# Two-layer trunk: gated FFNs, recurrent and pooling mixer, cross-attention, final norm

A Trainium2 kernel in Tile, and a series of changes to it. Each change is traced through the code, then its result is given.

Each layer runs an FFN, a mixer, cross-attention and a second FFN on a residual kept transposed in `xT`. Float32 operands are split into a high and a low part, and `mm3` adds three TensorE products into one PSUM tile; most FFN columns instead use a seven-product 2×2 block scheme in `Pairs`. `Weights` streams weights from HBM, loading and splitting a few entries ahead of their use, mostly into the 38 slots of tag "s". `Norm` squares the residual while `project` still produces it, and `tick` turns the sum into a row of inverse roots between matmuls. Tracked data dependencies, slot releases, `issue_after` and `keep_in_program_order` order the engines.

## The inputs

The reference program's inputs, by name, type and shape:

~~~text
x: float32 [1, 512, 1024]
mem: float32 [1, 256, 1024]
ffn1_norm: float32 [2, 1024]
ffn1_w1: float32 [2, 1024, 2816]
ffn1_w3: float32 [2, 1024, 2816]
ffn1_w2: float32 [2, 2816, 1024]
mix_norm: float32 [2, 1024]
w_in: float32 [2, 1024, 2560]
lb_logits: float32 [2, 512]
hgrn_norm: float32 [2, 512]
pool_w: float32 [2, 4, 128, 128]
pool_scale: float32 [2, 512]
w_out: float32 [2, 1024, 1024]
xa_norm: float32 [2, 1024]
mem_norm: float32 [2, 1024]
xa_wq: float32 [2, 1024, 1024]
xa_wkv: float32 [2, 1024, 2048]
xa_wo: float32 [2, 1024, 1024]
ffn2_norm: float32 [2, 1024]
ffn2_w1: float32 [2, 1024, 2816]
ffn2_w3: float32 [2, 1024, 2816]
ffn2_w2: float32 [2, 2816, 1024]
final_norm: float32 [1024]
~~~

## The kernel

This version passes the check below. Parts that the changes do not touch are left out, as marked.

~~~python
from contextlib import ExitStack, nullcontext
import concourse.bass as bass
import concourse.tile as tile
from concourse import mybir
from concourse._compat import with_exitstack
F32 = mybir.dt.float32
F32R = mybir.dt.float32r
I32 = mybir.dt.int32
AF = mybir.ActivationFunctionType
ALU = mybir.AluOpType
AX = mybir.AxisListType
P = 128
D = 1024
T = 512
M = 256
L = 2
NK = D // P
NT = T // P
DA = 512
H = 4
FF = 2816
NJ = FF // P
EPS = 1e-6
XH = 4
XSCALE = 256.0 ** -0.5
SLOTS = 38
PLAIN = (6, 4, 4, 4)
PARTS = ((0, 8), (8, 16), (16, 22))
VECS = {"ffn1_norm": 8, "mix_norm": 8, "xa_norm": 8, "mem_norm": 8, "ffn2_norm": 8,
        "hgrn_norm": 4, "pool_scale": 4, "lb_logits": 4}
MASKS = (1, 2, 4, 8, 16, 32)
VROW = {}
NV = 0
for _name, _n in VECS.items():
    VROW[_name] = NV
    NV += L * _n
@with_exitstack
def trunk_kernel(ctx: ExitStack, tc: tile.TileContext, ap: dict, out: bass.AP):
    nc = tc.nc
    pe, act, dve, pool = nc.tensor, nc.scalar, nc.vector, nc.gpsimd
    const = ctx.enter_context(tc.tile_pool(name="const", bufs=1))
    sp = ctx.enter_context(tc.tile_pool(name="sp", bufs=SLOTS))
    tp = ctx.enter_context(tc.tile_pool(name="tp", bufs=2))
    sm = ctx.enter_context(tc.tile_pool(name="sm", bufs=3))
    pacc = ctx.enter_context(tc.tile_pool(name="pacc", bufs=4, space=bass.MemoryType.PSUM))
    pp = ctx.enter_context(tc.tile_pool(name="pp", bufs=4, space=bass.MemoryType.PSUM))
    def acc_tile():
        return pacc.tile([P, 512], F32, tag="acc", name="acc")
    def ps_tile():
        return pp.tile([P, 512], F32, tag="ps", name="ps")
    def h_pair():
        t = s_tile([P, 2, 512], F32R, "h")
        return t[:, 0], t[:, 1]
    def s_tile(shape, dt, name):
        return sp.tile(shape, dt, tag="s", name=name)
    def split(hi, lo, src, scale=None):
        if scale is None:
            act.copy(hi, src)
            dve.tensor_tensor(lo, src, hi.bitcast(F32), op=ALU.subtract)
        else:
            act.activation(hi, src, AF.Copy, scale=scale)
            dve.scalar_tensor_tensor(lo, src, scale, hi.bitcast(F32), op0=ALU.mult, op1=ALU.subtract)
    pinned = []
    def mm3(o, a, b, start, stop, more=False):
        pe.matmul(o, a[0], b[0], start=start, stop=False, skip_group_check=more)
        pe.matmul(o, a[0], b[1], start=False, stop=False, skip_group_check=more)
        pe.matmul(o, a[1], b[0], start=False, stop=stop, skip_group_check=more)
    class Weights:
        SPLIT, LOAD, DEEP = 5, 7, 8
        def __init__(self):
            self.src, self.raw, self.hl, self.at, self.todo = [], {}, {}, 0, []
            self.deep = {}
            self.late, self.kept = [], False
        def cols(self, w, c):
            self.src.append((w[c], NK, P))
        def block(self, c1, c2):
            self.src.append((c1, c2))
        def rows(self, w, k, n, lo, hi):
            self.src.append((w.rearrange("(k p) d -> p k d", p=P)[:, k:k + n, lo:hi], n, hi - lo))
        def project(self, w, nk, order=None):
            for half in range(2):
                for g in groups(nk, order):
                    self.rows(w, g[0], len(g), half * 512, (half + 1) * 512)
        def ahead(self, i, n):
            m = 0
            while i < len(self.src) and m < n:
                yield i
                m += 2 if len(self.src[i]) == 2 else 1
                i += 1
        def start(self, n, back):
            s = len(self.src)
            for i in range(s - back, s + n):
                self.deep[i] = min(self.DEEP, s + n - i)
        def load(self, i):
            if i in self.raw or i in self.hl:
                return
            if len(self.src[i]) == 2:
                c1, c2 = self.src[i]
                s1, t1 = s_tile([P, NK, P], F32, "wsum"), s_tile([P, NK, P], F32, "raw")
                t2 = tp.tile([P, 512], F32, tag="sq", name="raw", bufs=4).rearrange("p (a b) -> p a b", b=P)
                nc.sync.dma_start(s1[:, :4], c1[:, :4])
                nc.sync.dma_start(s1[:, 4:], c2[:, :4])
                nc.sync.dma_start(t1, c1)
                tc.keep_in_program_order(nc.sync.dma_start(t2, c2[:, 4:]))
                nc.gpsimd.dma_start(s1, c2, accum_op=ALU.add)
                self.raw[i] = [t.rearrange("p a b -> p (a b)") for t in (t1, t2, s1)]
                return
            src, a, b = self.src[i]
            t = s_tile([P, 1024], F32, "raw")
            tv = t[:, :a * b].rearrange("p (a b) -> p a b", b=b)
            nc.sync.dma_start(tv, src)
            self.raw[i] = t
        def cut(self, i):
            if i in self.hl:
                return
            self.load(i)
            raw = self.raw.pop(i)
            if len(self.src[i]) == 2:
                r1, a22, s1 = raw
                halves = lambda t: (t[:, :512], t[:, 512:])
                a11, a12 = halves(r1)
                pair = lambda: (s_tile([P, 1024], F32R, "whi"), s_tile([P, 1024], F32R, "wlo"))
                s2 = s_tile([P, 1024], F32, "wsum")
                parts = []
                def summed():
                    self.keep(dve.tensor_tensor(s2[:, :512], s1[:, 512:], a11, op=ALU.add))
                    self.keep(dve.tensor_tensor(s2[:, 512:], s2[:, :512], a12, op=ALU.add))
                plain = len(self.src[i - 2]) == 3 and self.src[i - 2][1] == NK
                if not plain:
                    summed()
                    yield
                for src in (r1, s2, s1):
                    hi, lo = pair()
                    yield from self.halves(hi, lo, src)
                    parts += zip(halves(hi), halves(lo))
                    if plain and src is r1:
                        summed()
                        yield
                self.hl[i] = w = dict(zip(("a11", "a12", "q", "f", "c1", "s1"),
                                          [tuple(x.rearrange("p (a b) -> p a b", b=P) for x in p) for p in parts]))
                def rest():
                    t = s_tile([P, 2, 512], F32R, "w22")
                    w["a22"] = tuple(t[:, e].rearrange("p (a b) -> p a b", b=P) for e in range(2))
                    yield from self.halves(t[:, 0], t[:, 1], a22)
                w["rest"] = rest()
                return
            _, a, b = self.src[i]
            hi, lo = s_tile([P, 1024], F32R, "whi"), s_tile([P, 1024], F32R, "wlo")
            n = a * b
            yield from self.halves(hi[:, :n], lo[:, :n], raw[:, :n])
            self.hl[i] = tuple(t[:, :n].rearrange("p (a b) -> p a b", b=b) for t in (hi, lo))
        def halves(self, hi, lo, src):
            self.keep(act.copy(hi, src))
            yield
            self.keep(dve.tensor_tensor(lo, src, hi.bitcast(F32), op=ALU.subtract))
            yield
        def keep(self, ins):
            return tc.keep_in_program_order(ins) if self.kept else ins
        def step(self):
            while self.todo:
                if next(self.todo[0], self) is self:
                    self.todo.pop(0)
                else:
                    return
        def quarter(self, i, c, what):
            src, a, b = self.src[i]
            if i not in self.raw:
                self.raw[i] = s_tile([P, 1024], F32, "raw")
                self.hl[i] = tuple(s_tile([P, NK, P], F32R, x) for x in ("whi", "wlo"))
            t = self.raw[i].rearrange("p (a b) -> p a b", b=b)[:, 2 * c:2 * c + 2]
            if what == "load":
                nc.sync.dma_start(t, src[:, 2 * c:2 * c + 2])
            else:
                hi, lo = self.hl[i]
                split(hi[:, 2 * c:2 * c + 2], lo[:, 2 * c:2 * c + 2], t)
                if c == 3:
                    self.raw.pop(i)
        def next(self):
            i = self.at
            self.at += 1
            while self.todo:
                self.step()
            block = len(self.src[i]) == 2
            near = any(len(x) == 2 for x in self.src[i:i + 4])
            end = i >= len(self.src) - 9
            final = end and len(self.src[min(i + 1, len(self.src) - 1)]) != 2
            ahead = [*self.ahead(i, max((6 if final else 4 if block else 3) if near else self.SPLIT, self.deep.get(i, 0)))]
            for j in ahead:
                if j not in self.hl:
                    self.todo.append(self.cut(j))
                    if not block or j == i:
                        while self.todo:
                            self.step()
            for j in self.ahead(i, 5 if end else max(self.LOAD, self.deep.get(i, 0) + 2)):
                self.load(j)
            return self.hl.pop(i)
    def groups(nk, order=None):
        order = list(order or range(nk))
        return [order[i:i + 2] for i in range(0, nk, 2)]
    wts = Weights()
    STEPS = (3, 4, 7, 8, 11, 12, 15, 20, 25, 30, 35, 40, 45)
    MIX_OUT = [6, 7, 4, 5, 0, 1, 2, 3]
    POOL_ORDER = [3, 2, 1, 0]
    for l in range(L):
        for w1, w3, w2 in (("ffn1_w1", "ffn1_w3", "ffn1_w2"), ("ffn2_w1", "ffn2_w3", "ffn2_w2")):
            if len(wts.src):
                wts.start(2 * PLAIN[2 * l + (w1 == "ffn2_w1")], 6 if w1 == "ffn2_w1" else -2)
            for lo, hi in PARTS:
                for j in range(lo, hi):
                    if j < PLAIN[2 * l + (w1 == "ffn2_w1")]:
                        wts.cols(ap[w1][l], j)
                        wts.cols(ap[w3][l], j)
                    else:
                        wts.block(ap[w1][l][j], ap[w3][l][j])
                if hi == NJ and w1 == "ffn2_w1" and l == L - 1:
                    for k in range(lo, hi):
                        wts.rows(ap[w2][l], k, 1, 0, D)
# ... lines 218 to 234 left out
    xall = const.tile([P, NK, T], F32, name="xall")
    xT = [xall[:, d] for d in range(NK)]
    vec = const.tile([P, VROW["lb_logits"]], F32, name="vec")
    nc.scalar.dma_start(xall[:, :1], ap["x"][:, :1])
    late = VROW["lb_logits"]
    nc.sync.dma_start(vec[:, :late], ap["vec"][:, :late])
    BEGIN = (("w", 0, 0), ("w", 1, 0), ("x", 1, 2), ("w", 2, 0), ("w", 3, 0), ("x", 2, 3), *[("w", i, 1) for i in range(4)],
             ("x", 3, 4), ("x", 4, 6), *[("w", i, 2) for i in range(4)], ("x", 6, 8), *[("w", i, 3) for i in range(4)])
# ... lines 243 to 247 left out
    logits = const.tile([P, NV - late], F32, name="logits")
    nc.sync.dma_start(logits, ap["vec"][:, late:])
    fixed = const.tile([P, P + 16 + 64 * len(MASKS)], F32, name="fixed")
    nc.sync.dma_start(fixed, ap["fixed"])
# ... lines 252 to 256 left out
    ones = const.tile([P, P], F32, name="ones")
    pool.memset(ones, 1.0)
    ones_r = const.tile([P, P], F32R, name="ones_r")
    act.copy(ones_r, ones)
    nhalf = const.tile([P, 4], F32, name="nhalf")
    pool.memset(nhalf, -0.5)
    def vcol(name, l, i):
        c = VROW[name] + VECS[name] * l + i
        return vec[:, c:c + 1]
    lbt = const.tile([P, L, H], F32, name="lbt")
    olb = const.tile([P, L, H], F32, name="olb")
    def lower_bounds():
        lg = [logits[:, l * H:(l + 1) * H] for l in range(L)]
        lmx = sm.tile([P, H], F32, tag="lmx", name="lmx", bufs=1)
        le = sm.tile([P, L, H], F32, tag="le", name="le", bufs=1)
        lsum = sm.tile([P, H], F32, tag="lsum", name="lsum", bufs=1)
# ... lines 273 to 284 left out
    memr = const.tile([P, M], F32, name="memr")
    def prepare_mem():
# ... lines 287 to 290 left out
        mss = sm.tile([P, 2], F32, tag="mss", name="mss", bufs=1)
        for i in range(2):
            act.activation(mr[i], mr[i], AF.Square, accum_out=mss[:, i:i + 1])
        mrs = sm.tile([P, 2], F32, tag="mrs", name="mrs", bufs=1)
# ... lines 295 to 300 left out
    def col_rsqrt(sq, inv, tag, tile=acc_tile):
        ps = tile()
        for i in range(NT):
            last = pe.matmul(ps[:, i:i + 1], sq[:, i * P:(i + 1) * P], ones[:, 0:1], start=True, stop=True)
        v = sm.tile([P, NT], F32, tag="v", name="v")
        dve.tensor_scalar(v, ps[:, :NT], inv, EPS, op0=ALU.mult, op1=ALU.add)
        col = sm.tile([P, NT], F32, tag=tag, name=tag)
        pool.tensor_tensor(col, v, nhalf, op=ALU.pow)
        return col, last
    def diagonals(col, n=NT):
        dg = s_tile([P, 2, NT, P], F32R, "dg")
        hl = sm.tile([P, 2, NT], F32R, tag="chl", name="chl")
        dve.tensor_copy(hl[:, 0, :n], col)
        dve.tensor_tensor(hl[:, 1, :n], col, hl[:, 0, :n].bitcast(F32), op=ALU.subtract)
        eye = ident.rearrange("p (o t) -> p o t", o=1).broadcast_to([P, n, P])
        for c in range(2):
            on = hl[:, c, :n].bitcast(F32).rearrange("p (n o) -> p n o", o=1).broadcast_to([P, n, P])
            dve.tensor_tensor(dg[:, c, :n], eye, on, op=ALU.mult)
        return dg
    def col_to_row(dg, n=NT, tile=acc_tile):
        pr = tile()
        for c in range(2):
            last = pe.matmul(pr[:, :n * P], ones_r, dg[:, c, :n].rearrange("p a b -> p (a b)"), start=c == 0, stop=c == 1)
        return pr, last
    class Norm:
        def __init__(self, gain, l, row=True, late=2, rest=2, far=4, pin=False):
            self.gain, self.l, self.row, self.late, self.rest, self.FAR, self.pin = gain, l, row, late, rest, far, pin
            self.h = [None] * NK
            self.sq = self.far = None
            self.n = 0
            self.ticks = 0
            self.waiting = []
            self.r = self.col = None
        def add(self, d):
            self.part(d)
            for e in range(self.FAR) if d == 0 else (d,) if d >= self.FAR else ():
                self.square(e)
        def part(self, d):
            hi, lo = h_pair()
            split(hi, lo, xT[d], scale=vcol(self.gain, self.l, d))
            self.h[d] = (hi, lo)
        def square(self, d):
            if self.n == 0 < self.FAR:
                self.far = s = s_tile([P, T], F32, "far")
            else:
                tag, bufs = ("up", 3) if self.n > self.FAR > 0 else ("sq", 4)
                s = tp.tile([P, T], F32, tag=tag, name="sq", bufs=bufs)
            act.activation(s, xT[d], AF.Square)
            if 0 < self.n < self.FAR:
                nc.gpsimd.dma_start(self.far, s, accum_op=ALU.add)
            elif self.n == self.FAR:
                self.sq = s
            elif self.n > self.FAR:
                dve.tensor_tensor(self.sq, self.sq, s, op=ALU.add)
                if self.far is not None and self.n == NK - 1:
                    dve.tensor_tensor(self.sq, self.sq, self.far, op=ALU.add)
            self.n += 1
        def tick(self):
            self.ticks += 1
            last = None
            if self.ticks == self.late:
                self.col, last = col_rsqrt(self.sq, 1.0 / D, "rcol", ps_tile if self.pin else acc_tile)
                if self.row:
                    self.dg = diagonals(self.col)
            if self.ticks == self.late + self.rest and self.row:
                pr, last = col_to_row(self.dg)
                self.r = tp.tile([P, T], F32, tag="rrow", name="rrow", bufs=1)
                act.copy(self.r, pr)
                for fn in self.waiting:
                    fn()
            return last if self.pin else None
        def then(self, fn):
            if self.r is None:
                self.waiting.append(fn)
            else:
                fn()
    def project(nk, parts, f, after, order=None, tiles=(ps_tile, acc_tile), between=()):
        gs = groups(nk, order)
        between = list(between)
        late = []
        for half in range(2):
            accs = [tiles[half]() for _ in range(4)]
            for gi, g in enumerate(gs):
                whl = wts.next()
                n = len(g)
                last = gi == len(gs) - 1
                todo = [(c, e) for e in range(n) for c in range(4)]
                if last:
                    todo = [(c, e) for c in range(4) for e in range(n)]
                for c, e in todo:
                    a = (whl[0][:, e, c * P:(c + 1) * P], whl[1][:, e, c * P:(c + 1) * P])
                    mm3(accs[c], a, parts[g[e]], start=gi == 0 and e == 0, stop=last and e == n - 1)
                    if last and e == n - 1:
                        d = half * 4 + c
                        dve.scalar_tensor_tensor(xT[d], accs[c], f, xT[d], op0=ALU.mult, op1=ALU.add)
                        if half:
                            after(d)
                        else:
                            late.append(d)
                if between:
                    between.pop(0)()
                if half:
                    for d in late[:2]:
                        after(d)
                    late = late[2:]
    def col_matmul(ps, parts, n=T, tick=None):
        whl = wts.next()
        pin = pinned.pop(0) if pinned else None
        for k in range(NK):
            with tc.issue_after(pin.ins) if pin else nullcontext():
                mm3(ps[:, :n], (whl[0][:, k, :], whl[1][:, k, :]), parts[k], start=k == 0, stop=k == NK - 1)
            pin = tick() if tick and k % 2 else None
            if pin:
                pinned[:] = [pin] * 2
    HT = T // 2
    class Pairs:
        def __init__(self, norm):
            self.norm = norm
            self.b = {f: [s_tile([P, 2, 2, HT], F32R, "bhl") for _ in range(2)]
                      for f in ("b11", "b21", "b22", "t1", "t2", "t3", "t4")}
            self.open = None
            self.first = True
        def operands(self):
            n = self.norm
            top, low = ([s_tile([P, 2, T], F32, x) for _ in range(2)] for x in ("top", "low"))
            def scaled(ts, d0):
                for e in range(d0 % 4, d0 % 4 + 2):
                    dve.scalar_tensor_tensor(ts[e // 2][:, e % 2], xT[d0 // 4 * 4 + e], vcol(n.gain, n.l, d0 // 4 * 4 + e), n.r,
                                             op0=ALU.mult, op1=ALU.mult)
            def part(ts, half):
                return [t[:, :, half * HT:(half + 1) * HT] for t in ts]
            def cut(f, ts):
                for b, t in zip(self.b[f], two(ts[0]) if len(ts) == 1 else ts):
                    split(b[:, 0], b[:, 1], t)
            def sums(fn, a, b):
                t = s_tile([P, 4, HT], F32, "bsum")
                for i in range(2):
                    fn(t[:, 2 * i:2 * i + 2], a[i], b[i])
                return t
            def less(o, a, b):
                dve.tensor_tensor(o, a, b, op=ALU.subtract)
            def both(o, a, b):
                dve.scalar_tensor_tensor(o, a, -1.0, b, op0=ALU.mult, op1=ALU.subtract)
# ... lines 444 to 447 left out
            yield
            b11, b12 = part(top, 0), part(top, 1)
            cut("b11", b11)
            yield
# ... lines 452 to 457 left out
            yield
            b21, b22 = part(low, 0), part(low, 1)
            t2 = sums(both, two(t1), b22)
            yield
# ... lines 462 to 474 left out
        def product(self, ps, w, a, b, start):
            a, b = w[a], self.b[b]
            for k in range(4):
                wts.keep(pe.matmul(ps.rearrange("p (c t) -> p c t", t=HT), a[0][:, k], b[k // 2][:, :, k % 2],
                                   start=start and k == 0, stop=False, skip_group_check=True))
            for k in range(4):
                wts.keep(pe.matmul(ps[:, :HT], a[1][:, k], b[k // 2][:, 0, k % 2], start=False, stop=k == 3, skip_group_check=True))
        def copy(self, ps, cols):
            t = tp.tile([P, HT], F32, tag="keep", name="keep", bufs=6)
            wts.keep(act.copy(t, ps[:, cols]))
            return t
        def sum(self, o, a, b):
            wts.keep(dve.tensor_tensor(o, a, b, op=ALU.add))
        def block(self, out):
            w = wts.next()
            last, self.open = self.open, None
            z, v = ps_tile(), ps_tile()
            x, y = acc_tile(), acc_tile()
            first, self.first = self.first, False
            wts.kept = not first
            near, far = slice(0, HT), slice(HT, T)
            def shared():
                self.product(v, w, "s1", "t1", True)
                t = self.copy(v, far)
                self.sum(t, v[:, near], t)
                return t
            self.product(z, w, "a11", "b11", True)
            wts.keep(act.copy(x, z))
            if last:
                self.silu(last)
            elif not first:
                for _ in w["rest"]:
                    pass
            if not first:
                wts.step(), wts.step()
            if last:
                self.low(last)
            else:
                p5 = shared()
            if not first:
                wts.step()
            if last:
                self.joined(last)
            self.product(z, w, "q", "t2", False)
            wts.keep(act.copy(y, z))
            if first:
                wts.kept = True
                for _ in w["rest"]:
                    pass
                wts.step(), wts.step()
            else:
                wts.step(), wts.step()
            if last:
                p5 = shared()
# ... lines 529 to 553 left out
        def silu(self, o):
            wts.keep(act.activation(o.gate, o.gate, AF.Silu))
        def low(self, o):
            self.product(o.z, o.w, "a22", "t4", False)
            o.t = self.copy(o.z, slice(HT, T))
        def joined(self, o):
            self.sum(o.up[:, :HT], o.z[:, :HT], o.t)
            wts.keep(dve.scalar_tensor_tensor(o.up, o.up, -1.0, o.gate, op0=ALU.mult, op1=ALU.mult))
        def close(self):
            if self.open:
                self.silu(self.open)
                self.low(self.open)
                self.joined(self.open)
                split(self.open.a[0], self.open.a[1], self.open.up)
            self.open = None
    class Column:
        def __init__(self, a):
            self.a = a
            self.gate = tp.tile([P, T], F32, tag="gate", name="gate", bufs=4)
            self.up = tp.tile([P, T], F32, tag="up", name="up", bufs=3)
    def ffn(norm, plain, after, start=None, between=None):
        pairs = operands = None
        def steps(n=-(-14 // (2 * plain - 2))):
            nonlocal pairs, operands
            if norm.r is None:
                return
            if pairs is None:
                pairs = Pairs(norm)
                operands = pairs.operands()
            for _ in range(n):
                next(operands, None)
        for lo, hi in PARTS:
            a = []
            for j in range(lo, hi):
                if j >= plain:
                    ahl = s_tile([P, 2, T], F32R, "ahl")
                    a.append((ahl[:, 0], ahl[:, 1]))
                    for _ in operands:
                        pass
                    pairs.block(Column(a[-1]))
                    continue
                if start and j < 2:
                    if j == 0:
                        first = start(norm)
                    p1, p3 = first[2 * j:2 * j + 2]
                else:
                    p1, p3 = ps_tile(), None
                    col_matmul(p1, norm.h, tick=norm.tick)
                t1 = tp.tile([P, T], F32, tag="gate", name="t1", bufs=4)
                def left(p1=p1, t1=t1):
                    dve.tensor_tensor(t1, p1, norm.r, op=ALU.mult)
                    act.activation(t1, t1, AF.Silu)
                norm.then(left)
                steps()
                if p3 is None:
                    p3 = ps_tile()
                    col_matmul(p3, norm.h, tick=norm.tick)
                t3 = tp.tile([P, T], F32, tag="up", name="t3", bufs=3)
                ahl = s_tile([P, 2, T], F32R, "ahl")
                def right(p3=p3, t1=t1, t3=t3, ahl=ahl):
                    dve.tensor_tensor(t3, p3, norm.r, op=ALU.mult)
                    dve.tensor_tensor(t3, t1, t3, op=ALU.mult)
                    split(ahl[:, 0], ahl[:, 1], t3)
                norm.then(right)
                a.append((ahl[:, 0], ahl[:, 1]))
                steps()
            pairs.close()
            if hi == NJ and after is None:
                return a
            project(hi - lo, a, 0.5, after if hi == NJ else (lambda d: None), tiles=(acc_tile, ps_tile),
                    between=[lambda: next(between, None)] * 8 if between and hi == NJ else ())
    def mix(l, norm, mem, after):
# ... lines 626 to 630 left out
        pwr, pw = tp.tile([P, T], F32, tag="sq", name="pwr", bufs=4).rearrange("p (g c) -> p g c", c=P), s_tile([P, 2, 4, P], F32R, "pw")
        nc.sync.dma_start(pwr, ap["pool_w"][l])
        split(pw[:, 0], pw[:, 1], pwr)
        for h in range(H):
            ps = ps_tile()
            col_matmul(ps, norm.h, tick=norm.tick)
            def forget(h=h, ps=ps):
                z = tp.tile([P, T], F32, tag="gate", name="z", bufs=4)
                sn = tp.tile([P, T], F32, tag="up", name="sn", bufs=3)
                dve.tensor_tensor(z, ps, norm.r, op=ALU.mult)
                act.activation(sn, z, AF.Sigmoid, scale=-1.0)
                act.activation(z, z, AF.Sigmoid)
                dve.tensor_scalar(f[h // 2][:, h % 2], z, olb[:, l, h:h + 1], lbt[:, l, h:h + 1], op0=ALU.mult, op1=ALU.add)
                dve.tensor_scalar(kg[h // 2][:, h % 2], sn, olb[:, l, h:h + 1], None, op0=ALU.mult)
# ... lines 645 to 652 left out
        def products(a, b):
            t = tp.tile([P, T], F32, tag="sq", name="qk", bufs=4)
            hl = s_tile([P, 2, T], F32R, "qkp")
            pool.tensor_tensor(t if len(a.shape) == 2 else t.rearrange("p (h n) -> p h n", h=2), a, b, op=ALU.mult)
            split(hl[:, 0], hl[:, 1], t)
            return hl
        def column_sums(ps, hl):
            for c in range(2):
                pe.matmul(ps, ones_r, hl[:, c], start=c == 0, stop=c == 1)
        def place(g, m, rows):
            o = atd[g].rearrange("p h i (b e j) -> p (h i) b e j", e=2, j=m)[:, :, :, 1, :]
            src = rows.rearrange("p (x b j) -> p x b j", x=2 * NT, j=m)
            mk = masks[m].rearrange("p (o b j) -> p o b j", o=1, j=m).broadcast_to([P, 2 * NT, 64 // m, m])
            dve.copy_predicated(o, mk, src)
        keys = [None, None]
        def first_halves(g, m):
            keys[g] = tp.tile([P, T], F32, tag="sq", name="keys", bufs=4)
            src = kg[g].rearrange("p h (b e j) -> p h b e j", e=2, j=m)[:, :, :, 0, :]
            if m > 4:
                act.copy(keys[g].rearrange("p (h b j) -> p h b j", h=2, j=m), src)
                return
            for hh in range(2):
                dst = keys[g][:, hh * HT:(hh + 1) * HT].rearrange("p (i j b) -> p i b j", i=NT, j=m)
                act.copy(dst, src[:, hh].rearrange("p (i b) j -> p i b j", i=NT))
# ... lines 677 to 707 left out
        def levels():
# ... lines 709 to 713 left out
            for m in (1, 2, 4, 8, 16, 32, 64):
# ... lines 715 to 729 left out
                for g in range(2):
# ... lines 731 to 746 left out
                    nt_ = s_tile([P, 2, nb], F32, "tot") if m == 1 else sm.tile([P, 2, nb], F32, tag=f"tot{m}", name="tot", bufs=2)
# ... lines 748 to 762 left out
        def turn(h):
            ps = ps_tile()
            for i in range(NT - 1):
                pe.transpose(ps[:, i * P:(i + 1) * P], kg[h // 2][:, h % 2, i * P:(i + 1) * P], ident)
            kt[h] = tp.tile([P, T], F32, tag="sq", name="kt", bufs=4)
            act.copy(kt[h][:, :(NT - 1) * P], ps[:, :(NT - 1) * P])
# ... lines 769 to 779 left out
        def recurrent():
            yield from levels()
            turn(0), turn(1), turn(2)
            yield
        lev = recurrent()
        at = 0
        def tick():
            nonlocal at
            at += 1
            if at in STEPS:
                next(lev)
# ... lines 791 to 813 left out
        for g in POOL_ORDER:
# ... lines 815 to 826 left out
            pt = tp.tile([P, T], F32, tag="gate" if g % 2 else "up", name="pt", bufs=4 if g % 2 else 3)
# ... lines 828 to 832 left out
        def ready(g):
            t = s_tile([P, 2, T], F32R, "pthl")
            split(t[:, 0], t[:, 1], pts[g])
            pts[g] = t
        def pooled(g):
            if g:
                ready(g - 1)
            ps = ps_tile()
            mm3(ps, (pw[:, 0, g], pw[:, 1, g]), (pts[g][:, 0], pts[g][:, 1]), start=True, stop=True)
            hi, lo = h_pair()
            split(hi, lo, ps, scale=vcol("pool_scale", l, g))
            parts[4 + g] = (hi, lo)
        o = [None] * H
        def read(h):
# ... lines 847 to 853 left out
            sq = tp.tile([P, T], F32, tag="sq", name="osq", bufs=4)
            act.activation(sq, ps, AF.Square)
            ss = sm.tile([P, NT], F32, tag="oss", name="oss")
            dve.reduce_sum(ss, sq.rearrange("p (i d) -> p i d", d=P), axis=AX.X)
            dve.tensor_scalar(ss, ss, 1.0 / P, EPS, op0=ALU.mult, op1=ALU.add)
            col = sm.tile([P, NT], F32, tag="ocol", name="ocol")
            pool.tensor_tensor(col, ss, nhalf, op=ALU.pow)
            o[h] = tp.tile([P, T], F32, tag="gate" if h % 2 else "up", name="o", bufs=4 if h % 2 else 3)
            dve.tensor_tensor(o[h].rearrange("p (i d) -> p i d", d=P), ps.rearrange("p (i d) -> p i d", d=P),
                              col.rearrange("p (i o) -> p i o", o=1).broadcast_to([P, NT, P]), op=ALU.mult)
        def emit(h):
            ps = ps_tile()
            for i in range(NT):
                pe.transpose(ps[:, i * P:(i + 1) * P], o[h][:, i * P:(i + 1) * P], ident)
            t = tp.tile([P, T], F32, tag="sq", name="og", bufs=4)
            dve.scalar_tensor_tensor(t, ps, vcol("hgrn_norm", l, h), sg[h // 2][:, h % 2], op0=ALU.mult, op1=ALU.mult)
            hi, lo = h_pair()
            split(hi, lo, t)
            parts[h] = (hi, lo)
# ... lines 873 to 889 left out
    def xattn(l, norm, mn, after):
        kT = []
        for c in range(NK):
# ... lines 893 to 900 left out
            kf = tp.tile([P, M], F32, tag="keep", name="kf", bufs=6)
# ... lines 902 to 914 left out
        sr = sm.tile([P, NT], F32, tag="sr", name="sr", bufs=2)
        dve.tensor_scalar(sr, norm.col, XSCALE, None, op0=ALU.mult)
        pr = []
        for i in range(NT):
            sl = slice(i * P, (i + 1) * P)
            pi = s_tile([P, XH, M], F32, "p")
            mx = sm.tile([P, XH], F32, tag="mx", name="mx")
            su = sm.tile([P, XH], F32, tag="su", name="su")
# ... lines 923 to 937 left out
            for h in range(XH):
                dve.tensor_scalar(pi[:, h], pi[:, h], su[:, h:h + 1], None, op0=ALU.mult)
            pr.append(pi)
        v = [(s_tile([P, D], F32R, "vh"), s_tile([P, D], F32R, "vl")) for _ in range(2)]
        accs = [acc_tile() for _ in range(4)]
# ... lines 943 to 955 left out
        def turn(h):
            pT[h] = []
            for mc in range(2):
                ps = ps_tile()
                for i in range(NT):
                    pe.transpose(ps[:, i * P:(i + 1) * P], pr[i][:, h, mc * P:(mc + 1) * P], ident)
                t = s_tile([P, 2, T], F32R, "pT")
                split(t[:, 0], t[:, 1], ps)
                pT[h].append((t[:, 0], t[:, 1]))
        def read(h):
            for dc in range(2):
                ps = acc_tile()
                cs = slice(h * 256 + dc * P, h * 256 + (dc + 1) * P)
                for mc in range(2):
                    mm3(ps, (v[mc][0][:, cs], v[mc][1][:, cs]), pT[h][mc], start=mc == 0, stop=mc == 1)
                hi, lo = h_pair()
                split(hi, lo, ps)
                parts.append((hi, lo))
        turn(0), turn(1), read(0), turn(2), read(1), turn(3), read(2), read(3)
        project(NK, parts, 1.0, after)
    def finish(a):
        n = len(a)
        gain = s_tile([P, D], F32, "gain")
        nc.scalar.dma_start(gain, ap["final_norm"].broadcast_to([P, D]))
        twice = s_tile([P, P], F32, "twice")
        y = [s_tile([P, D], F32, "y") for _ in range(NT)]
        ss = sm.tile([P, NT, 3], F32, tag="fss", name="fss", bufs=1)
        def turn(i):
            for hf in range(2):
                ps = ps_tile()
                m = 2 if i == NT - 1 and hf else 4
                for c in range(m):
                    pe.transpose(ps[:, c * P:(c + 1) * P], xT[hf * 4 + c][:, i * P:(i + 1) * P], ident)
                act.copy(y[i][:, hf * 512:hf * 512 + m * P], ps[:, :m * P])
        def add(i, at, ps, lo, hi):
            yi = y[i][:, lo:hi]
            dve.scalar_tensor_tensor(yi, ps, 0.5, yi, op0=ALU.mult, op1=ALU.add)
            sq = tp.tile([P, 512], F32, tag="sq", name="fsq", bufs=4)
            act.activation(sq[:, :hi - lo], yi, AF.Square, accum_out=ss[:, i, at:at + 1])
        def sums(i):
            v = sm.tile([P, 1], F32, tag="fv", name="fv", bufs=4)
            dve.tensor_tensor(v, ss[:, i, 0:1], ss[:, i, 1:2], op=ALU.add)
            dve.tensor_scalar(v, v, 1.0 / D, EPS, op0=ALU.mult, op1=ALU.add)
            return v
        def inverse(v, early=None):
            root = sm.tile([P, 4], F32, tag="froot", name="froot", bufs=4)
            s, r, e, t = (root[:, c:c + 1] for c in range(4))
            if early:
                act.activation(s, early[0], AF.Sqrt, bias=early[1])
            else:
                act.activation(s, v, AF.Sqrt)
            dve.reciprocal(r, s)
            dve.tensor_scalar(e, v, r, r, op0=ALU.mult, op1=ALU.mult)
            dve.scalar_tensor_tensor(t, e, -3.0, r, op0=ALU.add, op1=ALU.mult)
            return t
        def scale(i, v):
            y0, y1, sl = y[i][:, :512], y[i][:, 512:], slice(i * P, (i + 1) * P)
            col = inverse(v)
            dve.scalar_tensor_tensor(y0, y0, col, gain[:, :512], op0=ALU.mult, op1=ALU.mult)
            nc.scalar.dma_start(out[0, sl, :512], y0)
            dve.scalar_tensor_tensor(y1, y1, col, gain[:, 512:], op0=ALU.mult, op1=ALU.mult)
            nc.sync.dma_start(out[0, sl, 512:], y1)
        def last(i, v, ps):
            y0, y1, sl = y[i][:, :384], y[i][:, 384:], slice(i * P, (i + 1) * P)
            sq = tp.tile([P, 512], F32, tag="sq", name="fsq", bufs=4)
            full = sm.tile([P, 1], F32, tag="fv", name="fv", bufs=4)
            act.activation(sq[:, :256], ps, AF.Square, scale=(0.25 / D) ** 0.5, accum_out=ss[:, i, 2:3])
            dve.scalar_tensor_tensor(y[i][:, 768:], ps, 0.5, gain[:, 768:], op0=ALU.mult, op1=ALU.mult)
            dve.tensor_tensor(full, ss[:, i, 2:3], v, op=ALU.add)
# ... lines 1025 to 1029 left out
        w = {}
        def products(ps, i, js, lo, hi, on=False):
            sl = slice(i * P, (i + 1) * P)
            for j in js:
                mm3(ps, (a[j][0][:, sl], a[j][1][:, sl]), (w[j][0][:, 0, lo:hi], w[j][1][:, 0, lo:hi]), start=j == 0 and not on,
                    stop=j == n - 1, more=on)
        accs = {(i, hf): acc_tile() for i in range(2) for hf in range(2)}
        for j in range(n):
# ... lines 1038 to 1042 left out
            if j < NT:
                turn(j)
        tc.keep_in_program_order(act.activation(gain, gain, AF.Copy, scale=-0.5))
        tc.keep_in_program_order(act.activation(twice, ident, AF.Copy, scale=2.0))
        i, k, js = 2, 3, range(n)
        accs = {(x, hf): ps_tile() for x in (i, k) for hf in range(2)}
# ... lines 1049 to 1056 left out
        for q in range(2):
            lo, ps = 512 + 256 * q, (accs[k, 1] if q else acc_tile())[:, :256]
            for c in range(2 * q):
                pe.matmul(ps[:, c * P:(c + 1) * P], xT[6 + c][:, k * P:(k + 1) * P], twice, start=c == 0, stop=False, skip_group_check=True)
            products(ps, k, js, lo, lo + 256, on=q == 1)
            if q == 0:
# ... lines 1063 to 1066 left out
    idle = acc_tile()
    def rest(n):
        for i in range(n):
            c = i % 4 * P
            pe.matmul(idle[:, c:c + P], ones, ones, start=i == 0, stop=True, skip_group_check=True)
    rest(13)
    norm = Norm("ffn1_norm", 0, late=1, rest=3, far=0, pin=True)
    for what, c, ce in (("x", 0, 1), *BEGIN):
        if what == "x":
            for d in range(c, ce):
                norm.part(d)
        else:
            wts.quarter(c, ce, "split")
    def begin(norm):
        ps = [ps_tile(), ps_tile(), acc_tile(), acc_tile()]
        w = {}
        for p, k in [(p, k) for q in ((0, 1), (2, 3)) for k in range(2) for p in q] + [(p, k) for k in range(2, NK) for p in range(4)]:
            if p not in w:
                w[p] = wts.next()
            mm3(ps[p], (w[p][0][:, k], w[p][1][:, k]), norm.h[k], start=k == 0, stop=k == NK - 1)
            while norm.n < NK and k > 4:
                norm.square(NK - 1 - norm.n)
            if p == 1 and k == 7:
                norm.tick()
        return ps
    def early():
        mem = prepare_mem()
        next(mem)
        yield
        yield
        lower_bounds()
        yield
        yield from mem
    for l in range(L):
        nxt = Norm("mix_norm", l)
        if l == 0:
            ffn(norm, PLAIN[0], nxt.add, start=begin, between=early())
        else:
            ffn(norm, PLAIN[2], nxt.add)
        norm, nxt = nxt, Norm("xa_norm", l, row=False)
        mn = []
        mem = memory(l, mn)
        mix(l, norm, mem, nxt.add)
        for _ in mem:
            pass
        norm, nxt = nxt, Norm("ffn2_norm", l, late=5, rest=3, pin=True)
        xattn(l, norm, mn, nxt.add)
        norm = nxt
        if l + 1 < L:
            nxt = Norm("ffn1_norm", l + 1, late=5, rest=3, pin=True)
            ffn(norm, PLAIN[1], nxt.add)
            norm = nxt
        else:
            finish(ffn(norm, PLAIN[3], None))
def _layout(inputs):
    import numpy as np
    a = {n: np.asarray(v) for n, v in inputs.items()}
    def cols(w):
        return w.reshape(L, NK, P, -1, P).transpose(0, 3, 2, 1, 4)
    def parts(x):
        return x.T.reshape(NK, P, -1).transpose(1, 0, 2)
    o = {"x": parts(a["x"][0]), "mem": a["mem"][0], "memT": parts(a["mem"][0])}
    s, t = np.arange(P)[:, None], np.arange(64)[None]
    pairs = [(s // (2 * m) == t // m) & (s // m % 2 == 0) for m in MASKS]
    o["fixed"] = np.concatenate([np.eye(P), np.broadcast_to(1 / np.arange(1, 17), (P, 16))] + pairs, 1).astype("float32")
    o["vec"] = np.concatenate([a[n].reshape(-1, P) for n in VECS]).T
    o["final_norm"] = a["final_norm"].reshape(1, D)
    for n in ("ffn1_w1", "ffn1_w3", "ffn2_w1", "ffn2_w3", "w_in", "xa_wq"):
# ... lines 1135 to 1142 left out
def kernel(**inputs):
    import concourse.bacc as _bacc
    import concourse.tile as _tile
    from concourse.bass_utils import run_bass_kernel_spmd as _run
    nc = _bacc.Bacc("TRN2", target_bir_lowering=False, num_devices=1)
    arrays, args = {}, {}
    for name, a in _layout(inputs).items():
        arrays[f"in_{name}_dram"] = a
        args[name] = nc.dram_tensor(f"in_{name}_dram", a.shape, mybir.dt.from_np(a.dtype), kind="ExternalInput").ap()
    out = nc.dram_tensor("out_0_dram", (1, T, D), F32, kind="ExternalOutput").ap()
    with _tile.TileContext(nc, schedule_with_timeline_sim=True) as tc:
        trunk_kernel(tc, args, out)
    r = _run(nc, [arrays], core_ids=[0])
    return r.results[0]["out_0_dram"]
~~~

## The check

Each version is built for the chip and then run in the instruction-level simulator with its race detector on. The run must end, and the outputs must be finite and agree with the reference within bounds. A version can fail by a data race (a PSUM bank conflict among them), a semaphore race, a deadlock, NaN or inf, wrong values, a read of memory that it has not written, or a refusal by the build. The simulator fills memory that was never written with NaN and refuses most reads of bytes that still belong to an earlier tile. Tile gives a tile its slot at its first write; tiles of one tag take their slots in the order in which the code first writes them, while other ready work may be reordered; a deadlock over slots is found when the kernel is built.

## Change 1, to the kernel above

~~~diff
--- before.py
+++ after.py
@@ -24,7 +24,7 @@
 XH = 4
 XSCALE = 256.0 ** -0.5
 SLOTS = 38
-PLAIN = (6, 4, 4, 4)
+PLAIN = (6, 3, 3, 3)
 PARTS = ((0, 8), (8, 16), (16, 22))
 VECS = {"ffn1_norm": 8, "mix_norm": 8, "xa_norm": 8, "mem_norm": 8, "ffn2_norm": 8,
         "hgrn_norm": 4, "pool_scale": 4, "lb_logits": 4}
@@ -90,7 +90,7 @@
         def start(self, n, back):
             s = len(self.src)
             for i in range(s - back, s + n):
-                self.deep[i] = min(self.DEEP, s + n - i)
+                self.deep[i] = min(self.DEEP, s + n - i + 2 * (i >= s))
         def load(self, i):
             if i in self.raw or i in self.hl:
                 return
@@ -189,8 +189,12 @@
                 if j not in self.hl:
                     self.todo.append(self.cut(j))
                     if not block or j == i:
+                        sooner = not block and len(self.src[j]) == 2 and i in self.deep
                         while self.todo:
                             self.step()
+                        if sooner:
+                            for _ in self.hl[j]["rest"]:
+                                pass
             for j in self.ahead(i, 5 if end else max(self.LOAD, self.deep.get(i, 0) + 2)):
                 self.load(j)
             return self.hl.pop(i)
@@ -332,6 +336,11 @@
             self.waiting = []
             self.r = self.col = None
         def add(self, d):
+            if self.pin and d >= self.FAR:
+                self.square(d)
+                for e in {NK - 2: [NK - 3], NK - 1: [NK - 2, NK - 1]}.get(d, [d - 1] if d > self.FAR else []):
+                    self.part(e)
+                return
             self.part(d)
             for e in range(self.FAR) if d == 0 else (d,) if d >= self.FAR else ():
                 self.square(e)
@@ -352,7 +361,7 @@
                 self.sq = s
             elif self.n > self.FAR:
                 dve.tensor_tensor(self.sq, self.sq, s, op=ALU.add)
-                if self.far is not None and self.n == NK - 1:
+                if self.far is not None and self.n == (self.FAR + 1 if self.pin else NK - 1):
                     dve.tensor_tensor(self.sq, self.sq, self.far, op=ALU.add)
             self.n += 1
         def tick(self):
@@ -1109,11 +1118,11 @@
         mix(l, norm, mem, nxt.add)
         for _ in mem:
             pass
-        norm, nxt = nxt, Norm("ffn2_norm", l, late=5, rest=3, pin=True)
+        norm, nxt = nxt, Norm("ffn2_norm", l, late=4, rest=3, pin=True)
         xattn(l, norm, mn, nxt.add)
         norm = nxt
         if l + 1 < L:
-            nxt = Norm("ffn1_norm", l + 1, late=5, rest=3, pin=True)
+            nxt = Norm("ffn1_norm", l + 1, late=4, rest=3, pin=True)
             ffn(norm, PLAIN[1], nxt.add)
             norm = nxt
         else:
~~~

The change lowers PLAIN to 3, deepens the weight lookahead, splits a22 early, squares before splitting in pinned norms, folds self.far earlier, and moves two norms to late=4. Two things are to be checked: whether every tag "s" tile gets a slot freed by work that does not depend on it, and whether self.sq holds all eight squares when tick calls col_rsqrt.

Call an FFN's first weight entry f; with `PLAIN` 3 its first block is f+6. In ffn2, `next()` at f has `self.deep[i]` 8, so its window is columns f to f+5, already cut, and the block, which it cuts. Live then are 12 column halves, 8 `h`, 6 block halves, 1 `w22` and 2 raw tiles of f+7: 29 of 38. ffn1 cuts its block at f+2.

`operands` adds 14 `bhl`, 4 `top` and `low` tiles and a `bsum` for each of `t1` to `t4`: 22. Should it wait, the remaining `col_matmul` calls need only `norm.h` and columns already cut, so they finish without another "s" tile and free both. What stays is 2 `ahl`, 7 block and 4 raw tiles: 13 + 22 = 35. No wait closes on itself.

In the norms at `late=4`, squares 0 to 3 go to `self.far`, square 4 is `self.sq`, and squares 5 to 7 are added, far with square 5. `project` traces `add(7)` before the FFN's fourth tick, so `col_rsqrt` depends on every add.

Verdict: it passes the check.

Result: the version passed the check.

## Change 2, on top of change 1

~~~diff
--- before.py
+++ after.py
@@ -90,7 +90,7 @@
         def start(self, n, back):
             s = len(self.src)
             for i in range(s - back, s + n):
-                self.deep[i] = min(self.DEEP, s + n - i + 2 * (i >= s))
+                self.deep[i] = min(self.DEEP, s + n - i)
         def load(self, i):
             if i in self.raw or i in self.hl:
                 return
@@ -189,12 +189,13 @@
                 if j not in self.hl:
                     self.todo.append(self.cut(j))
                     if not block or j == i:
-                        sooner = not block and len(self.src[j]) == 2 and i in self.deep
+                        self.kept = sooner = not block and len(self.src[j]) == 2 and i in self.deep
                         while self.todo:
                             self.step()
                         if sooner:
                             for _ in self.hl[j]["rest"]:
                                 pass
+                        self.kept = False
             for j in self.ahead(i, 5 if end else max(self.LOAD, self.deep.get(i, 0) + 2)):
                 self.load(j)
             return self.hl.pop(i)
@@ -361,7 +362,7 @@
                 self.sq = s
             elif self.n > self.FAR:
                 dve.tensor_tensor(self.sq, self.sq, s, op=ALU.add)
-                if self.far is not None and self.n == (self.FAR + 1 if self.pin else NK - 1):
+                if self.far is not None and self.n == NK - 1:
                     dve.tensor_tensor(self.sq, self.sq, self.far, op=ALU.add)
             self.n += 1
         def tick(self):
@@ -1118,7 +1119,7 @@
         mix(l, norm, mem, nxt.add)
         for _ in mem:
             pass
-        norm, nxt = nxt, Norm("ffn2_norm", l, late=4, rest=3, pin=True)
+        norm, nxt = nxt, Norm("ffn2_norm", l, late=5, rest=3, pin=True)
         xattn(l, norm, mn, nxt.add)
         norm = nxt
         if l + 1 < L:
~~~

The change holds the early block cut and its a22 split in program order through self.kept, clears the flag afterwards, and restores the original deep values, self.far fold and ffn2_norm late=5. Two things are to be checked: whether the kept splits can issue in order without waiting on slots that later work frees, and whether clearing self.kept in next() leaves the following instructions free of a deadlock.

Let f be the FFN's first entry; the block is f+6. `next()` at f+2 has no block among entries f+2 to f+5, so `self.SPLIT` 5 yields four columns and the block, and the flag is set. Live then are 8 column halves, 8 `h`, 1 `ahl` and 2 raw tiles: 19, plus what `operands` has written, at most 14 `bhl`, 4 `top` and `low` and 4 `bsum`.

If a held split lacks a slot, columns f+2 to f+5 can run. They are cut already, their `pe.matmul` is not held, and their results fill the four "ps" tiles, which columns f and f+1 leave through VectorE work traced before the splits. That frees 16 slots. Then 1 `ahl`, 22 of `operands`, 7 block tiles and 2 raw of f+7 are 32 of 38, so the held splits go through in their order.

`self.kept = False` follows the cut. `block` calls `wts.next()` first and then sets `wts.kept = not first`, so its own holds stand. Cuts made with the flag clear get no such hold, so clearing it adds no edge to close a circle.

Verdict: it passes the check.

Result: the version passed the check.

## Change 3, on top of change 1

~~~diff
--- before.py
+++ after.py
@@ -336,11 +336,6 @@
             self.waiting = []
             self.r = self.col = None
         def add(self, d):
-            if self.pin and d >= self.FAR:
-                self.square(d)
-                for e in {NK - 2: [NK - 3], NK - 1: [NK - 2, NK - 1]}.get(d, [d - 1] if d > self.FAR else []):
-                    self.part(e)
-                return
             self.part(d)
             for e in range(self.FAR) if d == 0 else (d,) if d >= self.FAR else ():
                 self.square(e)
@@ -361,7 +356,7 @@
                 self.sq = s
             elif self.n > self.FAR:
                 dve.tensor_tensor(self.sq, self.sq, s, op=ALU.add)
-                if self.far is not None and self.n == (self.FAR + 1 if self.pin else NK - 1):
+                if self.far is not None and self.n == NK - 1:
                     dve.tensor_tensor(self.sq, self.sq, self.far, op=ALU.add)
             self.n += 1
         def tick(self):
@@ -1118,7 +1113,7 @@
         mix(l, norm, mem, nxt.add)
         for _ in mem:
             pass
-        norm, nxt = nxt, Norm("ffn2_norm", l, late=4, rest=3, pin=True)
+        norm, nxt = nxt, Norm("ffn2_norm", l, late=5, rest=3, pin=True)
         xattn(l, norm, mn, nxt.add)
         norm = nxt
         if l + 1 < L:
~~~

The change restores the original Norm.add order, the self.far fold at the last square and late=5 for ffn2_norm, keeping PLAIN at 3, the deeper lookahead and the early a22 split. Two things are to be checked: whether the "h", "whi", "wlo" and "w22" tiles fit the "s" slots in written order, and whether self.sq is complete when col_rsqrt reads it at each norm's late tick.

With f the FFN's first entry, the first block is f+6. In the project before ffn2, `next()` at f-1 leaves 14 weight halves and 2 raw block tiles; 2 `parts`, `far` and eight `h` bring that to 27. At f come 12 column halves, 8 `h`, 6 block halves, 1 `w22` and 2 raw tiles of f+7: 29 of 38. Each `h` is written by `part(d)` after `xT[d]`, in index order.

`operands` may add 14 `bhl`, 4 `top` and `low` and 4 `bsum`. If it waits, the remaining `col_matmul` calls need only `norm.h` and columns already cut. They free 8 `h` and the halves, leaving 2 `ahl`, 7 block and 4 raw tiles, and 13 + 22 = 35.

`add(0)` traces squares 0 to 3, `add(4)` writes `self.sq`, and `add(5)` to `add(7)` add the rest, far with the last. `project` returns before the FFN ticks. Tick 4 ends the first column and tick 5 falls in the second, so at either the matmuls of `col_rsqrt` read `self.sq` behind all its adds.

Verdict: it passes the check.

Result: the version passed the check.
